# A change to a kernel

A Trainium2 kernel in raw Bass. Each change is traced through the code before it is run; then its result is given, and at the end why.

## The inputs

From the reference program:

~~~python
D_MODEL = 1024
BATCH = 1
SEQ = 256
DEPTH = 2
BRANCH_WIDTH = D_MODEL // 2
N_BRANCHES = 4
ATT_HEADS = 8
ATT_KV_HEADS = 2
ATT_HEAD_DIM = BRANCH_WIDTH // ATT_HEADS
ROT_DIM = ATT_HEAD_DIM // 4
ROPE_THETA = 500000.0
IDX_HEADS = 4
IDX_HEAD_DIM = 64
INDEX_TOPK = 256
Q_BLOCK = 128
RWKV_HEAD = 64
RWKV_HEADS = BRANCH_WIDTH // RWKV_HEAD
RWKV_DECAY_LORA = 32
RWKV_A_LORA = 32
RWKV_GATE_LORA = 96
RWKV_GN_EPS = 64e-5
POOL_WINDOWS = (2, 4, 8, 16)
POOL_GROUPS = len(POOL_WINDOWS)
POOL_GROUP_DIM = BRANCH_WIDTH // POOL_GROUPS
RET_HEADS = 8
RET_KEY_DIM = BRANCH_WIDTH // 2 // RET_HEADS
RET_VALUE_DIM = BRANCH_WIDTH // RET_HEADS
RET_CHUNK = 128
RET_THETA = 10000.0
RET_GN_EPS = 1e-6
D_FF = 4 * D_MODEL
NORM_EPS = 1e-5
A_COLS = (ATT_HEADS * ATT_HEAD_DIM, ATT_KV_HEADS * ATT_HEAD_DIM, ATT_KV_HEADS * ATT_HEAD_DIM,
          IDX_HEADS * IDX_HEAD_DIM, IDX_HEAD_DIM, IDX_HEADS)
C_COLS = (BRANCH_WIDTH,)
N_A = sum(A_COLS)
N_B = sum(B_COLS)
N_C = sum(C_COLS)
def setup_inputs(seed=0):
    out = dict(first_inputs(seed))
    for name, value in second_inputs(seed + 1).items():
        if name != "x":
            out[name + "_2"] = value
    return out
def setup_inputs(seed=0):
    import zlib
    import numpy as np
    out = dict(_drawn_inputs(seed))
    spreads = {}
    factors = {'rwkv_w2': 2.946,
     'rwkv_a0': 2.865,
     'rwkv_k_k': 2.706,
     'norm_mix_2': 6.007,
     'norm_ffn_2': 4.68,
     'gdn_a_log_2': 3.624,
     'gdn_o_norm_2': 8.0,
     'mla_q_norm_2': 8.0,
     'mla_kv_norm_2': 8.0,
     'final_norm_2': 2.958}
    for name, (base, spread) in spreads.items():
        noise = np.random.default_rng([zlib.crc32(name.encode()), seed]).standard_normal(out[name].shape)
        drawn = base * np.exp(spread * noise) if base else spread * noise
        out[name] = jnp.asarray(drawn.astype(out[name].dtype))
    for name, factor in factors.items():
        out[name] = (out[name] * factor).astype(out[name].dtype)
    return out
~~~

## The kernel

This version passes the check below. Parts that the changes do not touch are left out, as marked.

~~~python
from collections import defaultdict
from contextlib import ExitStack
from itertools import islice
import numpy as np
import concourse.bass as bass
from concourse import mybir
F32 = mybir.dt.float32
F32R = mybir.dt.float32r
U32 = mybir.dt.uint32
I32 = mybir.dt.int32
ALU = mybir.AluOpType
ACT = mybir.ActivationFunctionType
AX = mybir.AxisListType
P = 128
S = 256
TT = S // P
D = 1024
KD = D // P
DEPTH = 2
# ... lines 20 to 27 left out
NKEY = 128
PH, PK = 8, 16
EARLY, EARLY_ROUTER = 32, 24
STAGING = 4
FULL_AT = {1: 0, 2: 1, 3: 2, 5: 3, 6: 4, 7: 5}
FULL = 96
RING = 8
BANKS = 3
# ... lines 36 to 54 left out
    for base in range(0, P, period):
# ... lines 56 to 125 left out
def positive(n):
    return not isinstance(n, int) or n > 0
def two_stacks(nc, io, out):
    ctx = ExitStack()
    with ctx:
        sems = {}
        def sem(name):
            if name not in sems:
                sems[name] = ctx.enter_context(nc.semaphore(name))
            return sems[name]
# ... lines 136 to 140 left out
        def rounded(name, over, first, shape):
            t = nc.alloc_sbuf_tensor_at(name, shape, F32R, offset=address[over] + 4 * first)
            return t[(slice(None),) * len(shape)]
        arena = sb("arena", [P, 32768])
        ring = sb("ring", [P, RING, 1024])
        xT = sb("xT", [P, KD, S])
        hT = sb("hT", [P, KD, S])
# ... lines 148 to 153 left out
        mod = sb("mod", [P, DEPTH, MOD])
        cond = sb("cond", [P, 8])
        small = sb("small", [P, 128])
        early_g = vec[:, 0:2, :].rearrange("p a b -> p (a b)")
        gelu = tab[:, 0, :, :]
        w_high, w_low = rounded("w_high", "wT", 0, [P, 2, S]), rounded("w_low", "tab", 0, [P, 2, S])
# ... lines 160 to 166 stand in the diff
            return cst[:, at:at + n]
        def area(at, *dims):
            n = int(np.prod(dims))
            v = arena[:, at:at + n]
# ... lines 171 to 181 left out
        def vcol(tile, rows, name, j=0):
            return vec[:, tile, rows[name][0] + j:rows[name][0] + j + 1]
        units = []
        tiles = {}
        stage_units = {}
        def unit_of(src, rows, k, n, dup=1):
            return [(rows, k, n * d, n, src, n * dup) for d in range(dup)]
# ... lines 189 to 193 left out
        for l in range(DEPTH):
            w = io["w_in"][l]
# ... lines 196 to 200 left out
            for name, src, r in (("w2", "rwkv_w2", 32), ("a2", "rwkv_a2", 32), ("g2", "rwkv_g2", 96)):
                for j in range(4):
                    tile((name, l, j), [unit_of(io[src][l, :, P * j:P * j + P].rearrange("(k p) n -> p k n", p=r),
# ... lines 204 to 218 left out
            for j in range(4):
                tile(("pool", l, j), [unit_of(io["pool_w"][l, j].rearrange("(k p) n -> p k n", p=P), P, 1, P)], P)
# ... lines 221 to 391 left out
        hidden_high = rounded("hidden_high", "arena", 25856, [P, KD, S])
# ... lines 393 to 450 left out
        gates = arena[:, :].rearrange("p (t e) -> p t e", e=NKEY)
        one_d = uT[:, 0, :].rearrange("p (b t e) -> p b t e", b=2, t=4)
        one_p = uT[:, 1, :].rearrange("p (b t e) -> p b t e", b=2, t=4)
        moe_t = area(0, TT, D)
        out_t = area(0, TT, D)
# ... lines 456 to 496 left out
            out += [(q_t[:, j, :], ("q", l, j), "rot_att") for j in range(4)]
            out += [(qi_t[:, j, :], ("qi", l, j), "rot_att") for j in range(2)]
            return out + [(ki_t[:, 0, :], ("ki", l), "rot_att")]
        def ret_rope(l):
# ... lines 501 to 506 stand in the diff
            return ring[:, 4, (n % STAGING) * S:(n % STAGING) * S + S]
        def beside_conv():
            return [("z", j) for j in range(4)] + [(name, j) for name in ("mq", "mk", "mv") for j in range(4)]
        def moba_rope():
# ... lines 511 to 514 left out
        def dsa_jobs():
            out = []
            for i in range(TT):
                for h in range(8):
                    r, g, q, ns = slice(64 * (h % 2), 64 * (h % 2) + 64), h // 4, slice(i * P, i * P + P), P * (i + 1)
                    out.append(dict(scores=[(q_t[r, h // 2, q], k_t[r, g, 0:ns])], ns=ns, scale=64 ** -0.5,
                                    bias=selbias[:, i, 0:ns], values=[v_t[:, g, t, :] for t in range(i + 1)],
                                    rows=r, dest=oA[r, h // 2, q]))
# ... lines 523 to 525 left out
        def moba_jobs():
            out = []
            for h in range(4):
                for i in range(TT):
                    q, ns = slice(i * P, i * P + P), P * (i + 1)
                    out.append(dict(scores=[(mq_t[:, h, q], mk_t[:, h, 0:ns])], ns=ns, scale=128 ** -0.5,
                                    bias=causal_bias(i), values=[mv_t[:, h, t, :] for t in range(i + 1)],
                                    rows=slice(0, P), dest=mix_t[:, 4 + h, q]))
# ... lines 534 to 543 left out
        def mla_jobs():
            out = []
            for h in range(8):
                for i in range(TT):
                    q, ns = slice(i * P, i * P + P), P * (i + 1)
                    out.append(dict(scores=[(qn_t[:, h, q], kn_t[:, h, 0:ns]), (qr_t[:, h // 2, q], kr2_t[:, h % 2, 0:ns])],
                                    ns=ns, scale=192 ** -0.5, bias=causal_bias(i),
                                    values=[lv_t[:, h, t, :] for t in range(i + 1)],
                                    rows=slice(0, P), dest=mix_t[:, h, q], projected=[("kn", h), ("lv", h)]))
            return out
        SETUP = DEPTH * (12 + len(SHIFTED) + 3) + 7
# ... lines 555 to 569 left out
        def vector_rows(eng, i, spec, name, src):
            at, n = spec[name]
            eng.dma_start(rows_in[at:at + n, i, 0:src.shape[-1]], src).then_inc(sem("setup_in"), 16)
        def matrix(src):
            return src.rearrange("(a b) -> a b", b=P)
        def layer_rows(eng, l):
# ... lines 576 to 579 left out
            for name, c0, n in SHIFTED:
                src = io["rwkv_mu"][l:l + 1, c0:c0 + n]
# ... lines 582 to 594 left out
        def _(eng):
# ... lines 596 to 602 left out
            def stream(label, moving, tokens=False, width=S):
# ... lines 604 to 608 left out
                for u in range(count):
                    m = use(label)
                    rows, k, _, _, _, w = units[m][0]
# ... lines 612 to 621 left out
                    ins.then_inc(sem("unit_done"), 1)
            def stream_split(label, high, low, ready=(None, None)):
# ... lines 624 to 627 left out
                for u in range(count):
# ... lines 629 to 633 left out
                    for part, (w, x) in enumerate(((wl, high), (wh, low), (wh, high))):
                        for i in range(k):
                            if part < 2 and ready[part]:
                                eng.wait_ge(sem(ready[part]), pe.next(ready[part]))
# ... lines 638 to 640 left out
                    ins.then_inc(sem("unit_done"), 1)
# ... lines 642 to 646 left out
                tile_ready("h_ready", KD * (norms[0] - 1) + i + 1)
# ... lines 648 to 677 left out
            def raw_tiles(labels, raw, width, square_in):
                base = KD * raws[0]
                raws[0] += 1
                for a, label in enumerate(labels):
# ... lines 682 to 693 left out
                    ins.then_inc(sem("unit_done"), 1)
            def raw_columns(labels, raw, bank):
# ... lines 696 to 704 left out
                for k in range(KD):
                    square_sum(square, k, KD, bank)
                    tile_ready("raw_ready", base + k + 1)
                    for b, wv in views:
                        ins = eng.matmul(PB[b][:, 0:S + 1], wv[:, k, :], raw[:, k, :], start=(k == 0), stop=(k == KD - 1))
                        if k == KD - 1:
                            ins.then_inc(sem("unit_done"), 1)
# ... lines 712 to 967 left out
            def experts(l):
# ... lines 969 to 971 left out
                for j in range(4):
# ... lines 973 to 976 left out
                    for a in range(4):
                        ins = eng.transpose(PB[t % BANKS][:, a * P:a * P + P], slot_view(m, P, 4, P)[:, a, :], C("ident"))
                    ins.then_inc(sem("unit_done"), 1)
# ... lines 980 to 997 left out
                for tt in range(TT):
                    for i in range(3):
                        ins = eng.transpose(PB[i][:, tt * P:tt * P + P], pick_t[:, i, tt, :], C("ident"))
                ins.then_inc(sem("pickT_mm"), 1)
# ... lines 1002 to 1008 stand in the diff
                if k % 4 == 3:
                    ins.then_inc(sem("u_turned"), 1)
            def early_score(l, n, k):
                if k == 0:
                    eng.wait_ge(sem("uH_ready"), 2 * n + 2 + 2 * NKEY * l)
                    if positive(n - 1 + NKEY * l):
                        eng.wait_ge(sem("gelu_done"), n - 1 + NKEY * l)
                ins = eng.matmul(PB[6 + n % 2][:, 0:S], early_uT(n, k, k + 1), hT[:, k, :], start=(k == 0), stop=(k == KD - 1))
                if k == KD - 1:
                    ins.then_inc(sem("exp_mm"), 1)
            def gate_matrices(l):
                base = 64 * l
                def group(n):
# ... lines 1022 to 1029 left out
                    ins.then_inc(sem("gate_mm"), 1)
                for n in range(EARLY_ROUTER, EARLY):
                    for k in range(KD):
                        group(8 * (n - EARLY_ROUTER) + k)
                        early_score(l, n, k)
                        if n + 1 < EARLY:
                            early_turn(l, n + 1, k)
# ... lines 1037 to 1051 stand in the diff
                    if positive(i * 6 + (f + fbase - 1)):
# ... lines 1053 to 1058 stand in the diff
                def combine(i, j, first=False, last=False):
                    b = j % 2
                    eng.wait_ge(sem("wL_ready"), i * 8 + (j + 1 + base))
                    for q in range(2):
# ... lines 1063 to 1066 left out
                            ps = PB[2 * tt + q][:, :]
                            eng.matmul(ps, w_low[:, b, t], v_high[:, d], start=first, stop=False)
                            eng.matmul(ps, w_high[:, b, t], v_low[:, j % 4, d], start=False, stop=False)
                            ins = eng.matmul(ps, w_high[:, b, t], v_high[:, d], start=False, stop=last)
# ... lines 1071 to 1083 stand in the diff
                eight(15)
                combine(15, 7, last=True)
                for k in range(KD):
                    if k % 4 == 0:
                        eng.wait_ge(sem("experts0_ev"), pe.next("experts0_ev"))
                        eng.wait_ge(sem("experts1_ev"), pe.next("experts1_ev"))
                    for tt in range(TT):
                        ins = eng.transpose(PB[4 + k // 2][:, (k % 2) * S + tt * P:(k % 2) * S + tt * P + P],
                                            moe_t[:, tt, k * P:k * P + P], C("ident"))
                    if k % 2:
                        ins.then_inc(sem("moe_mm"), 1)
            def gdn(l, fill):
# ... lines 1096 to 1111 left out
                for b in range(8):
                    ins = eng.transpose(PB[6 + b // 4][:, (b % 4) * P:(b % 4) * P + P], gcols[:, b, :], C("ident"))
# ... lines 1114 to 1116 left out
                for b in range(8):
# ... lines 1118 to 1124 left out
                    eng.transpose(ps[:, S:384], gk[:, h, q], C("ident"))
                    eng.transpose(ps[:, 384:512], gv[:, h, q], C("ident")).then_inc(sem("gdn_products"), 1)
                    if b in GDN_TOKENS:
                        projects(1)
                for b in range(8):
# ... lines 1130 to 1133 left out
                    eng.transpose(ps[:, 0:P], MT[:, b, :], C("ident"))
                    eng.transpose(ps[:, P:S], qk_t[:, b, :], C("ident")).then_inc(sem("gdn_products"), 1)
# ... lines 1136 to 1202 left out
            def mix_ended(bank, wv):
                for i in range(4):
                    ins = eng.matmul(PB[bank][:, 0:S], wv[:, i, :], mix_t[:, i, :], start=False, stop=(i == 3))
                ins.then_inc(sem("unit_done"), 1)
# ... lines 1207 to 1301 left out
        def _(eng):
            act = Counts()
            copied = [0]
            def evac(label, dest, func=ACT.Copy, **kw):
# ... lines 1306 to 1308 left out
                eng.wait_ge(sem("unit_done"), last_unit(label))
                src = PB[t % BANKS][0:n, 0:S]
                if len(dest.shape) == 3:
                    n = dest.shape[2]
                    src = PB[t % BANKS][:, 0:S].rearrange("p (a b) -> p a b", b=P)[:, :, 0:n]
                if dest.shape[-1] == 1:
                    src = PB[t % BANKS][:, 0:1]
                if dest.shape[-1] == 512:
                    src = PB[t % BANKS][:, :]
# ... lines 1318 to 1320 left out
                eng.activation(dest, src, func, **kw).then_inc(sem(done), 1)
# ... lines 1322 to 1326 left out
            def raw_of(k, raw, gains):
                eng.activation(raw[:, k, 0:S], xT[:, k, :], ACT.Copy, scale=gains[:, k:k + 1]).then_inc(sem("raw_ready"), 1)
# ... lines 1329 to 1338 left out
                    eng.activation(hT[:, k, :], hT[:, k, :], ACT.Identity, bias=mod[:, l, at:at + 1]).then_inc(sem("h_ready"), 1)
# ... lines 1340 to 1374 left out
            def attention_parts(jobs, moba=False):
# ... lines 1376 to 1380 left out
                def columns(j):
# ... lines 1382 to 1385 left out
                    eng.activation(probsT[:, j % 2, 0:job["ns"]], turn_bank(j, moba)[:, 0:job["ns"]],
                                   ACT.Copy).then_inc(sem("pT_ready"), 1)
                def outputs(j):
                    job = jobs[j]
                    eng.wait_ge(sem("pv_mm"), act.next("pv_mm"))
                    eng.activation(job["dest"], turn_bank(j, moba)[job["rows"], 256:384],
                                   ACT.Copy).then_inc(sem("pv_out"), 1)
# ... lines 1393 to 1405 left out
            def inverse(blocks, fill=iter(())):
                for n in range(5):
                    for g in range(blocks // 4):
                        eng.wait_ge(sem("sq_mm"), act.next("sq_mm"))
                        if n < 4:
                            eng.activation(MS[:, 4 * g:4 * g + 4, :].rearrange("p a b -> p (a b)"), PB[4 + 2 * g][:, :],
                                           ACT.Copy).then_inc(sem("sq_ev"), 1)
# ... lines 1413 to 1436 left out
            def retention(l, fill):
                for h in range(8):
                    r = slice(64 * (h % 2), 64 * (h % 2) + 64)
                    eng.wait_ge(sem("ret_out_mm"), act.next("ret_out_mm"))
                    eng.activation(oD[r, h // 2, :], PB[4 + h % 2][r, 0:S], ACT.Copy).then_inc(sem("ret_out_ev"), 1)
# ... lines 1442 to 1444 left out
            def rwkv(l, fill):
                for half in range(2):
                    for label in islice(fill, FILL_PLACED[half]):
                        projected(label)
                    for b in range(8):
                        eng.wait_ge(sem("block_mm"), act.next("block_mm"))
                        eng.activation(TOK[:, b, :, :].rearrange("p a b -> p (a b)"), PB[5 + 2 * (b % 2)][:, 0:384],
                                       ACT.Copy).then_inc(sem("tok_ev"), 1)
                    inverse(8, fill)
                    for c in range(2):
# ... lines 1455 to 1457 left out
                        eng.activation(US.rearrange("p a b -> p (a b)"), PB[5][:, :], ACT.Copy).then_inc(sem("u_ev"), 1)
# ... lines 1459 to 1472 left out
            def rounded_hidden(norm, high):
                for k in range(KD):
                    eng.wait_ge(sem("h_ready"), KD * norm + k + 1)
                    eng.activation(high[:, k, :], hT[:, k, :], ACT.Copy).then_inc(sem("hidden_high"), 1)
            high_made = [0]
            def weights_high(label, ahead=HIGH - 1):
                end = min(split_end(label) + ahead, split_end(last_in_parts(label)))
                for q in range(high_made[0], end):
# ... lines 1481 to 1483 left out
                    if q >= HIGH:
                        eng.wait_ge(sem("unit_done"), split_units[q - HIGH] + 1)
                    eng.activation(high_of(n)[:, 0:size], ring[:, n % RING, 0:size],
                                   ACT.Copy).then_inc(sem("weight_high"), 1)
# ... lines 1488 to 1506 left out
            def gdn(fill):
# ... lines 1508 to 1552 left out
                for b in range(8):
                    eng.wait_ge(sem("uw_mm"), act.next("uw_mm"))
                    eng.activation(uw_t[:, b, :], PB[4 + b % 4][:, 0:S], ACT.Copy).then_inc(sem("uw_ev"), 1)
                exps, columns, outputs = attention_parts(moba_jobs(), moba=True)
                for c in range(4):
# ... lines 1558 to 1563 left out
                    ins = eng.activation(mix_t[:, 0:4, CH * c:CH * c + CH],
                                         PB[5][:, 0:S].rearrange("p (a b) -> p a b", b=CH), ACT.Copy)
# ... lines 1566 to 1577 left out
            def experts(l):
# ... lines 1579 to 1586 left out
                for tt in range(TT):
                    for b in range(4):
                        eng.wait_ge(sem("key_mm"), act.next("key_mm"))
                        eng.activation(key_t[:, tt, 4 * b:4 * b + 4, :].rearrange("p a b -> p (a b)"), PB[4 + b][:, :],
                                       ACT.Copy).then_inc(sem("key_ev"), 1)
                for q in range(2):
                    early_columns(l, 0, q)
                for n in range(EARLY_ROUTER):
                    for q in range(2):
                        early_columns(l, n + 1, q)
                    early_gelu(l, n)
                    if n == EARLY_ROUTER - 4:
                        eng.wait_ge(sem("gate_logits"), act.next("gate_logits"))
                        eng.activation(cv, cv, ACT.Exp).then_inc(sem("gate_exp"), 1)
                eng.wait_ge(sem("pickT_mm"), act.next("pickT_mm"))
# ... lines 1602 to 1609 stand in the diff
                    eng.wait_ge(sem("exp_mm"), n - 1 + NKEY * l)
                eng.activation(early_uT(n, 4 * q, 4 * q + 4), PB[4 + q][:, :], ACT.Copy).then_inc(sem("uH_ready"), 1)
            def early_gelu(l, n):
                eng.wait_ge(sem("exp_mm"), n + 1 + NKEY * l)
                if n >= STAGING:
                    eng.wait_ge(sem(f"e_stored{n % STAGING}"), 16 * (n // STAGING + EARLY // STAGING * l))
                eng.activation(staging(n), PB[6 + n % 2][:, 0:S], ACT.Gelu).then_inc(sem("gelu_done"), 1)
            def gate_matrices(l):
                base = 64 * l
                for n in range(EARLY_ROUTER, EARLY):
                    for k in range(KD):
                        g = 8 * (n - EARLY_ROUTER) + k
                        eng.wait_ge(sem("gate_mm"), g + (1 + base))
# ... lines 1623 to 1633 stand in the diff
                        eng.wait_ge(sem("u_turned"), i * 12 + (2 * f + 2 * fbase + q + 1))
                        eng.activation(u_parts[:, 0, d], PB[4 + q][:, :], ACT.Copy).then_inc(sem("uH_ready"), 1)
                def activate(i, j):
                    b = j % 2
                    if j in FULL_AT:
                        eng.wait_ge(sem("exp_mm"), i * 6 + (FULL_AT[j] + 1 + fbase))
                    if positive(i * 16 + (2 * j - 2 + 2 * base)):
                        eng.wait_ge(sem("v_free"), i * 16 + (2 * j - 2 + 2 * base))
                    if j in FULL_AT:
                        eng.activation(gelu[:, b, :], PB[6 + FULL_AT[j] % 2][:, 0:S], ACT.Gelu).then_inc(sem("gelu_done"), 1)
                    eng.wait_ge(sem("weighed"), i * 8 + (j + 1 + base))
                    eng.activation(w_high[:, b, :], gelu[:, b, :], ACT.Copy).then_inc(sem("wH_ready"), 1)
                    eng.wait_ge(sem(f"v_full{j % 4}"), i * 32 + (16 * (j // 4 + 1) + 512 * l))
                    for q in range(2):
                        d = slice(q * 512, q * 512 + 512)
                        if positive(i * 16 + (2 * j + q - 1 + 2 * base)):
                            eng.wait_ge(sem("v_free"), i * 16 + (2 * j + q - 1 + 2 * base))
# ... lines 1651 to 1659 stand in the diff
                eight(15)
                eng.wait_ge(sem("v_free"), 2 * (base + NKEY))
                for q in range(2):
                    eng.activation(moe_t[:, 0, q * 512:q * 512 + 512], PB[q][:, :], ACT.Copy).then_inc(sem("experts0_ev"), 1)
# ... lines 1664 to 1669 left out
            eng.activation(vec[:, :, :].rearrange("p a b -> p (a b)"), PB[6][:, :], ACT.Copy).then_inc(sem("vec_ready"), 1)
            for l in range(DEPTH):
# ... lines 1672 to 1703 left out
                for j in range(DFF // P):
# ... lines 1705 to 1714 left out
                    eng.activation(up_high[:, j, :], up_t[:, j, :], ACT.Copy).then_inc(sem("up_high"), 1)
# ... lines 1716 to 1755 left out
            for q in range(2):
                eng.wait_ge(sem("out_mm"), act.next("out_mm"))
                eng.activation(out_t[:, 0, q * 512:q * 512 + 512], PB[q][:, :], ACT.Copy).then_inc(sem("out_ready"), 1)
        @block.gpsimd
        def _(eng):
# ... lines 1761 to 1777 left out
            def load_mod(l, i):
# ... lines 1779 to 1781 left out
                eng.dma_start(mod_w[0][:, i % 2, :], io["mod_w_2"][layer][P * k:P * k + P, 1024 * g:1024 * g + 1024]).then_inc(
                    sem(f"mod_in{i % 2}"), 16)
            def means(l):
                n = S + 16
                for g in range(4):
                    copied_out(("pc", l, g))
                    src = pc_t[:, g, :]
                    for k in range(g + 1):
                        dst = (pool_a, pool_b)[k % 2][:, 0, :]
                        lo, d = 2 ** (k + 1) - 1, 2 ** k
                        tt_(dst[:, lo:n], src[:, lo:n], src[:, lo - d:n - d], ALU.add).then_inc(sem("pool_step"), 1)
                        eng.wait_ge(sem("pool_step"), pool.next("pool_step"))
                        src = dst
                    x = pc_t[:, g, 16:n]
                    ts_(pooled[:, g, :], src[:, 16:n], 2.0 ** -(g + 1), None, ALU.mult).then_inc(sem("pool_step"), 1)
                    eng.wait_ge(sem("pool_step"), pool.next("pool_step"))
                    tt_(pooled[:, g, :], pooled[:, g, :], x, ALU.subtract).then_inc(sem("pool_step"), 1)
                    eng.wait_ge(sem("pool_step"), pool.next("pool_step"))
                    first = C("pool_first")[:, 16 * g:16 * g + 16]
                    tt_(pooled[:, g, 0:16], src[:, 16:32], first, ALU.mult).then_inc(sem("pool_step"), 1)
# ... lines 1802 to 1806 left out
            def gate_rows(l):
                base = 64 * l
                eng.wait_ge(sem("pickT_ev"), l + 1)
                for n in range(64):
                    b = n % 2
                    if n >= 2:
                        eng.wait_ge(sem("pool_rows"), n - 1 + base)
                        eng.wait_ge(sem("gate_mm"), n - 1 + base)
# ... lines 1815 to 1818 left out
            for l in range(DEPTH):
                eng.wait_ge(sem("h_ready"), KD * (2 * l + 1))
# ... lines 1821 to 1826 left out
                eng.dma_start(decay_t, io["decay"].rearrange("p (a b) -> p a b", b=384)).then_inc(sem("decay_in"), 16)
                for b in (2, 0, 3):
                    gated(l, b)
            eng.wait_ge(sem("h_ready"), 5 * KD)
            for i, name in enumerate(("gdn_a_log_2", "gdn_dt_bias_2")):
                eng.dma_start(ab_t[:, 0, 4 * i:4 * i + 4], io[name].to_broadcast([P, 4])).then_inc(sem("decay_in"), 16)
            for l in range(DEPTH):
                gate_rows(l)
        @block.sync
        def _(eng):
            sp = Counts()
            def table(dst, src):
                eng.dma_start(dst, src).then_inc(sem("tables_in"), 16)
            loaded = [0]
            def load_mod(l, i):
# ... lines 1842 to 1846 left out
                eng.dma_start(mod_w[1][:, i % 2, :], io["mod_w_2"][layer][P * k:P * k + P, 1024 * g:1024 * g + 1024]).then_inc(
                    sem(f"mod_full{i % 2}"), 16)
            def load_units(end):
                for n in range(loaded[0], end):
                    l, q = mlp_at.get(n, (0, 0))
# ... lines 1852 to 1856 left out
                    if n - RING + 1 > 0:
                        eng.wait_ge(sem("unit_done"), n - RING + 1)
                    for rows, k, at, width, src, total in units[n]:
                        eng.dma_start(slot_view(n, rows, k, total)[:, :, at:at + width], src).then_inc(
                            sem(f"w_full{n % RING}"), 16)
                loaded[0] = max(loaded[0], end)
            def early_loads(l):
                def store(n):
# ... lines 1865 to 1871 stand in the diff
                    eng.dma_start(ring[:, n % 2, :], io["peer_u_2"][l][e * P:e * P + P, :]).then_inc(sem(f"u_full{n % 2}"), 16)
                    if n >= 4:
                        store(n - 4)
                store(EARLY - 4)
                store(EARLY - 3)
                for f in range(2):
                    eng.wait_ge(sem("u_turned"), 2 * (EARLY - 1 + f) + 2 * NKEY * l)
                    u_load(l, 0, f + 1, f)
                store(EARLY - 2)
# ... lines 1881 to 1887 stand in the diff
            def load_experts(l):
                base, fbase = NKEY * l, NKEY * l + EARLY
                def eight(i):
                    start = isinstance(i, int) and i == 0
                    for j in range(8):
                        if j in FULL_AT:
                            if not (start and j <= 2):
                                eng.wait_ge(sem("u_turned"), i * 12 + (2 * FULL_AT[j] - 2 + 2 * fbase))
                                u_load(l, i, j, FULL_AT[j])
                        else:
                            if positive(i * 8 + (j - 3 + base)):
                                eng.wait_ge(sem("weighed"), i * 8 + (j - 3 + base))
                            if start and j == 0:
                                for b in range(STAGING):
                                    eng.wait_ge(sem(f"e_stored{b}"), 16 * (EARLY // STAGING) * (l + 1))
                            eng.dma_start(early_g, early_d[rows_from(i, j // 4, 2), :]).then_inc(sem("early_full"), 16)
                        if positive(i * 16 + (2 * j - 6 + 2 * base)):
                            eng.wait_ge(sem("v_free"), i * 16 + (2 * j - 6 + 2 * base))
                        eng.dma_start(ring[:, 2 + j % 4, :], io["peer_v_2"][l][rows_from(i, j), :]).then_inc(
                            sem(f"v_full{j % 4}"), 16)
                early_loads(l)
                eng.wait_ge(sem("exp_mm"), NKEY * l + EARLY)
# ... lines 1910 to 1912 left out
                eng.wait_ge(sem("u_turned"), 2 * NKEY * (l + 1))
                eng.wait_ge(sem("v_free"), 2 * NKEY * (l + 1))
            eng.dma_start(cst[:, 0:FIRST_CONSTS], io["consts"][:, 0:FIRST_CONSTS]).then_inc(sem("x_in"), 16)
            for tt in range(TT):
                eng.dma_start(x_in[:, tt, :], io["x"][0, tt * P:tt * P + P, :]).then_inc(sem("x_in"), 16)
# ... lines 1918 to 1921 left out
            for i, name in enumerate(("positions", "positions_2")):
                table(ipos[:, i, :], io[name].to_broadcast([P, S]))
            table(cst[:, FIRST_CONSTS:], io["consts"][:, FIRST_CONSTS:])
            for l in range(DEPTH):
                load_units(stage_units[l])
                load_experts(l)
            for q in range(2):
                d = slice(q * 512, q * 512 + 512)
                eng.wait_ge(sem("out_ready"), q + 1)
                eng.wait_ge(sem("experts1_ev"), 2 * DEPTH + q + 1)
# ... lines 1932 to 1934 left out
        def _(eng):
# ... lines 1936 to 1980 left out
            def gains(l, which, raw):
                rows = VEC2[("norm_mix", "norm_ffn")[which] + str(l)][0]
                scale = mod[:, l, 24 * which + 8:24 * which + 16]
                stt_(gains_m, scale, 1.0, vec[:, 2, rows:rows + 8], ALU.add, ALU.mult).then_inc(sem("dve_step"), 1)
# ... lines 1985 to 1987 left out
            def raw_out(label, dest, relu=False):
                t = tiles[label][0]
                ps, col = PB[t % BANKS], small[:, 44:45]
                eng.wait_ge(sem("unit_done"), last_unit(label))
# ... lines 1992 to 2002 left out
            def two_norms():
                fg = VEC3["final_norm_g"][0]
                eng.wait_ge(sem("ss_ready"), dve.next("ss_ready"))
                ts_(rstd2, PB[4][:, 0:S], 1.0 / D, 1e-5, ALU.mult, ALU.add).then_inc(sem("dve_step"), 1)
                eng.wait_ge(sem("dve_step"), dve.next("dve_step"))
                stt_(rstd, rstd2, 1e-6 * D, PB[5][:, 0:S], ALU.mult, ALU.add).then_inc(sem("ss_read"), 1)
# ... lines 2009 to 2041 left out
            def indexer(l):
                copied_out(("wi", l))
                a, w = idx[:, 0, :], work[:, 0, :]
                for i in range(TT):
# ... lines 2046 to 2059 left out
                    src = a
                    for n in range(TOPK // 8):
                        eng.max(m8, src[:, 0:ns]).then_inc(sem("dve_step"), 1)
                        eng.wait_ge(sem("dve_step"), dve.next("dve_step"))
                        if n < TOPK // 8 - 1:
                            eng.match_replace(w[:, 0:ns], m8, src[:, 0:ns], TAKEN).then_inc(sem("dve_step"), 1)
                            eng.wait_ge(sem("dve_step"), dve.next("dve_step"))
                            src = w
# ... lines 2068 to 2213 left out
            def rwkv(l):
# ... lines 2215 to 2219 left out
                for half in range(2):
                    def part(x, r):
# ... lines 2222 to 2242 left out
                        tt_(INV[:, b, :], MS[:, b, :], C("ident"), ALU.add).then_inc(sem("block_ev"), 1)
# ... lines 2244 to 2271 left out
            def shift(label):
                kind, l, j = label
                t, _, _, n = tiles[label]
                to = shifted[kind[1:]][0:n, j, 1:S]
# ... lines 2276 to 2313 left out
            def split_hidden(high=hidden_high, low=h_low):
                for k in range(KD):
                    eng.wait_ge(sem("hidden_high"), dve.next("hidden_high"))
                    tt_(low[:, k, :], hT[:, k, :], high[:, k, :].bitcast(F32), ALU.subtract).then_inc(sem("hidden_split"), 1)
# ... lines 2318 to 2342 left out
            def gdn():
# ... lines 2344 to 2359 left out
                eng.wait_ge(sem("decay_in"), 16 * (DEPTH + 2))
# ... lines 2361 to 2392 left out
                tt_(eg_t[:, 1, :, :], gl_t[:, :, 4:8], gl_t[:, :, 0:4], ALU.subtract).then_inc(sem("gdn_scalar_in"), 1)
# ... lines 2394 to 2422 left out
                for b in range(8):
# ... lines 2424 to 2427 left out
                    tt_(INV[:, b, :], ps[:, 0:P], C("ident"), ALU.add).then_inc(sem("gdn_tr"), 1)
# ... lines 2429 to 2435 left out
                for c in range(4):
# ... lines 2437 to 2439 left out
                    tt_(vn_t[r], u, PB[4][r, :].rearrange("p (a b) -> p a b", b=P), ALU.subtract).then_inc(sem("gv_ev"), 1)
# ... lines 2441 to 2490 left out
            def logits(t):
# ... lines 2492 to 2494 left out
                tt_(cv[:, t, :, :], cv[:, t, :, :], esum[:, 0, t, :].unsqueeze(2).to_broadcast([P, 8, 16]),
                    ALU.subtract).then_inc(sem(done), 1)
# ... lines 2497 to 2547 left out
            def gate_rows(l):
                base = 64 * l
                eng.wait_ge(sem("pickT_ev"), dve.next("pickT_ev"))
                for n in range(64):
                    b, two = n % 2, slice(n * 4, n * 4 + 2)
                    if n >= 2:
                        eng.wait_ge(sem("one_rows"), n - 1 + base)
                        eng.wait_ge(sem("gate_mm"), n - 1 + base)
                    tt_(one_p[:, b, 0:2, :], C("iota").unsqueeze(1).to_broadcast([P, 2, NKEY]),
                        selT[:, 1, two].unsqueeze(2).to_broadcast([P, 2, NKEY]), ALU.is_equal)
                    for j in range(4):
                        at = slice(n * 4 + j, n * 4 + j + 1)
                        ins = ts_(one_d[:, b, j, :], C("iota"), selT[:, 0, at], selT[:, 2, at], ALU.is_equal, ALU.mult)
# ... lines 2561 to 2566 stand in the diff
                        eng.wait_ge(sem("uH_ready"), i * 12 + (2 * f + 2 * fbase + q + 1))
                        tt_(u_parts[:, 1, d], PB[4 + q][:, :], u_parts[:, 0, d].bitcast(F32), ALU.subtract).then_inc(sem("uL_ready"), 1)
                def weigh(i, j):
                    b = j % 2
                    e = i * 8 + j
                    col = slice(e, e + 1) if isinstance(e, int) else bass.ds(e, 1)
                    w = gelu[:, b, :]
                    if j in FULL_AT:
                        eng.wait_ge(sem("gelu_done"), i * 6 + (FULL_AT[j] + 1 + fbase))
                        active = w
                    else:
                        eng.wait_ge(sem("early_full"), i * 32 + (16 * (j // 4 + 1) + 512 * l))
                        if positive(i * 16 + (2 * j - 2 + 2 * base)):
# ... lines 2580 to 2583 left out
                    tt_(w_low[:, b, :], w, w_high[:, b, :].bitcast(F32), ALU.subtract).then_inc(sem("wL_ready"), 1)
                    for q in range(2):
                        d = slice(q * 512, q * 512 + 512)
                        eng.wait_ge(sem("vH_ready"), i * 16 + (2 * j + q + 1 + 2 * base))
# ... lines 2588 to 2599 stand in the diff
                    eight(i)
                eight(15)
                eng.wait_ge(sem("v_free"), 2 * (base + NKEY))
                for q in range(2):
# ... lines 2604 to 2619 left out
            for l in range(DEPTH):
                inv_norm(D, 1e-5)
# ... lines 2622 to 2626 left out
                scaled(hT, vec[:, l, 0:8], "h_ready")
# ... lines 2628 to 2660 left out
                for j in range(DFF // P):
# ... lines 2662 to 2669 left out
                    tt_(up_low[:, j, :], up_t[:, j, :], up_high[:, j, :].bitcast(F32), ALU.subtract).then_inc(sem("up_split"), 1)
# ... lines 2671 to 2719 left out
def kernel(**inputs):
# ... lines 2721 to 2725 left out
    arrays, io = {}, {}
# ... lines 2727 to 2729 left out
    for name, a in laid_out.items():
        arrays[f"in_{name}"] = a
        io[name] = nc.dram_tensor(f"in_{name}", a.shape, _mybir.dt.from_np(a.dtype), kind="ExternalInput").ap()
# ... lines 2733 to 2735 left out
~~~

## The check

Each version is built for the chip and then run in the instruction-level simulator with its race detector on. The run must end, and the outputs must be finite and agree with the reference within bounds. A version can fail by a data race, a semaphore race, a deadlock, NaN or inf, wrong values, a read of memory that it has not written, or a refusal by the build. The simulator fills memory that was never written with NaN and refuses most reads of bytes that still belong to an earlier tile.

## Change 1, to the kernel above

~~~diff
--- before.py
+++ after.py
@@ -160,7 +160,8 @@
         u_parts = rounded("u_parts", "uT", 0, [P, 2, 1024])
         v_high = rounded("v_high", "selT", 0, [P, 1024])
         v_low = rounded("v_low", "ring", 2 * 1024, [P, 4, 1024])
-        h_high, h_low = rounded("h_high", "ring", 6 * 1024, [P, KD, S]), rounded("h_low", "hT", 0, [P, KD, S])
+        h_turned = ring[:, 6:8, :].rearrange("p b (k s) -> p (b k) s", s=S)
+        h_high, h_low = rounded("h_high", "hT", 0, [P, KD, S]), rounded("h_low", "ring", 6 * 1024, [P, KD, S])
         PB = [ctx.enter_context(nc.psum_tensor(f"bank{i}", [P, 512], F32)) for i in range(8)]
         def C(name):
             at, n = CONST_AT[name]
@@ -501,6 +502,14 @@
             return ([(rq_t[:, j, :], ("rq", l, j), "rot_ret") for j in range(2)]
                     + [(rk_t[:, j, :], ("rk", l, j), "rot_ret") for j in range(2)])
         early_d = nc.dram_tensor("early_scores", (EARLY * P, S), F32).ap()
+        QUADS, RUN = 4, D // 4
+        FULL_LOAD = 16 * QUADS
+        U_SLOT = 16 * (EARLY // 2) + FULL_LOAD * (FULL // 2)
+        H_PARTS = 4
+        def hidden_part(x, n):
+            return x[:, 2 * n:2 * n + 2, :]
+        def blocks_of(f, q):
+            return ring[:, f % 2, :].rearrange("p (e k j) -> p k e j", e=QUADS, j=32)[:, 4 * q:4 * q + 4]
         def early_uT(n, first, end):
             return ring[:, 2 + n % 2, first * P:end * P]
         def staging(n):
@@ -1002,7 +1011,7 @@
                 eng.wait_ge(sem("pickT_ev"), pe.next("pickT_ev"))
             def early_turn(l, n, k):
                 if k == 0:
-                    eng.wait_ge(sem(f"u_full{n % 2}"), 16 * (n // 2 + 1) + 1024 * l)
+                    eng.wait_ge(sem(f"u_full{n % 2}"), 16 * (n // 2 + 1) + U_SLOT * l)
                 if k % 4 == 0 and positive(2 * n - 1 + k // 4 + 2 * NKEY * l):
                     eng.wait_ge(sem("uH_ready"), 2 * n - 1 + k // 4 + 2 * NKEY * l)
                 ins = eng.transpose(PB[4 + k // 4][:, (k % 4) * P:(k % 4) * P + P], ring[:, n % 2, k * P:k * P + P], C("ident"))
@@ -1037,15 +1046,6 @@
                 eng.wait_ge(sem("gate_ev"), base + 64)
             def expert_tiles(l):
                 base, fbase, lbase = NKEY * l, NKEY * l + EARLY, FULL * l
-                def turn(i, f):
-                    eng.wait_ge(sem(f"u_full{f % 2}"), i * 48 + (16 * (f // 2 + 1 + EARLY // 2) + 1024 * l))
-                    for q in range(2):
-                        if positive(i * 12 + (2 * f + 2 * lbase + q - 1)):
-                            eng.wait_ge(sem("uL_ready"), i * 12 + (2 * f + 2 * lbase + q - 1))
-                        for k in range(4):
-                            ins = eng.transpose(PB[4 + q][:, k * P:k * P + P],
-                                                ring[:, f % 2, (4 * q + k) * P:(4 * q + k) * P + P], C("ident"))
-                        ins.then_inc(sem("u_turned"), 1)
                 def score(i, f):
                     b = f % 2
                     eng.wait_ge(sem("uL_ready"), i * 12 + (2 * f + 2 + 2 * lbase))
@@ -1053,6 +1053,8 @@
                         eng.wait_ge(sem("gelu_done"), i * 6 + (f + fbase - 1))
                     products = [(part, moving, k) for part, moving in ((1, h_high), (0, h_low), (0, h_high)) for k in range(KD)]
                     for n, (part, moving, k) in enumerate(products):
+                        if isinstance(i, int) and i == 0 and f == 0 and n < 2 * KD and k % 2 == 0:
+                            eng.wait_ge(sem("h_split" if moving is h_low else "hH_ready"), H_PARTS * l + k // 2 + 1)
                         ins = eng.matmul(PB[6 + b][:, 0:S], u_parts[:, part, k * P:k * P + P], moving[:, k, :],
                                          start=(n == 0), stop=(n == len(products) - 1))
                     ins.then_inc(sem("exp_mm"), 1)
@@ -1071,13 +1073,10 @@
                         ins.then_inc(sem("v_free"), 1)
                 def eight(i):
                     for j in range(8):
-                        if j + 1 in FULL_AT:
-                            turn(i, FULL_AT[j + 1])
                         if j in FULL_AT:
                             score(i, FULL_AT[j])
                         if j or not isinstance(i, int) or i:
                             combine(i, j - 1, first=isinstance(i, int) and i == 0 and j == 1)
-                eng.wait_ge(sem("h_split"), l + 1)
                 eight(0)
                 with eng.Fori(1, 15) as i:
                     eight(i)
@@ -1602,8 +1601,6 @@
                 for i in range(3):
                     ins = eng.activation(selT[:, i, :], PB[i][:, 0:S], ACT.Copy)
                 ins.then_inc(sem("pickT_ev"), 1)
-                eng.wait_ge(sem("unit_done"), stage_units[l])
-                eng.activation(h_high, hT, ACT.Copy).then_inc(sem("hH_ready"), 1)
             def early_columns(l, n, q):
                 eng.wait_ge(sem("u_turned"), 2 * n + q + 1 + 2 * NKEY * l)
                 if n >= 2:
@@ -1623,11 +1620,14 @@
                         eng.activation(arena[:, g * 512:g * 512 + 512], PB[g % 2][:, :], ACT.Copy).then_inc(sem("gate_ev"), 1)
                         if k % 4 == 3 and n + 1 < EARLY:
                             early_columns(l, n + 1, k // 4)
-                    early_gelu(l, n)
+                    if n + 1 < EARLY:
+                        early_gelu(l, n)
             def expert_tiles(l):
                 base, fbase = NKEY * l, NKEY * l + EARLY
                 def u_high(i, f):
-                    if positive(i * 6 + (f + fbase)):
+                    if isinstance(i, int) and i == 0 and f == 0:
+                        eng.wait_ge(sem("gate_mm"), 64 * (l + 1))
+                    else:
                         eng.wait_ge(sem("exp_mm"), i * 6 + (f + fbase))
                     for q in range(2):
                         d = slice(q * 512, q * 512 + 512)
@@ -1651,9 +1651,15 @@
                         eng.activation(v_high[:, d], ring[:, 2 + j % 4, d], ACT.Copy).then_inc(sem("vH_ready"), 1)
                 def eight(i):
                     for j in range(8):
-                        if j + 1 in FULL_AT:
+                        if j + 1 in FULL_AT and not (isinstance(i, int) and i == 0 and j == 0):
                             u_high(i, FULL_AT[j + 1])
                         activate(i, j)
+                u_high(0, 0)
+                eng.wait_ge(sem("h_turned"), 256 * (l + 1))
+                eng.wait_ge(sem("exp_mm"), NKEY * l + EARLY)
+                for n in range(H_PARTS):
+                    eng.activation(hidden_part(h_high, n), hidden_part(h_turned, n), ACT.Copy).then_inc(sem("hH_ready"), 1)
+                early_gelu(l, EARLY - 1)
                 eight(0)
                 with eng.Fori(1, 15) as i:
                     eight(i)
@@ -1865,7 +1871,12 @@
                     eng.wait_ge(sem("gelu_done"), n + 1 + NKEY * l)
                     eng.dma_start(early_d[n * P:n * P + P, :], staging(n)).then_inc(sem(f"e_stored{n % STAGING}"), 16)
                 eng.wait_ge(sem("unit_done"), loaded[0])
+                eng.wait_ge(sem("h_ready"), KD * (2 * DEPTH + 2 * l + 2))
                 for n in range(EARLY):
+                    if 4 <= n < 20:
+                        a, m = (n - 4) // 4, n % 4
+                        eng.dma_start(h_turned[32 * a:32 * a + 32, m:KD:4, :],
+                                      hT[32 * m:32 * m + 32, 2 * a:2 * a + 2, :]).then_inc(sem("h_turned"), 16)
                     if n >= 2:
                         eng.wait_ge(sem("u_turned"), 2 * n - 2 + 2 * NKEY * l)
                     e = 4 * n
@@ -1881,7 +1892,10 @@
                 store(EARLY - 1)
             def u_load(l, i, j, f):
                 rows = slice(j * P, j * P + P) if isinstance(i, int) and i == 0 else rows_from(i, j)
-                eng.dma_start(ring[:, f % 2, :], io["peer_u_2"][l][rows, :]).then_inc(sem(f"u_full{f % 2}"), 16)
+                for a in range(QUADS):
+                    to = ring[32 * a:32 * a + 32, f % 2, :].rearrange("p (e c) -> p e c", c=RUN)
+                    src = io["peer_u_2"][l][rows, RUN * a:RUN * a + RUN].rearrange("(e i) c -> i e c", e=QUADS)
+                    eng.dma_start(to, src).then_inc(sem(f"u_full{f % 2}"), 16)
             def rows_from(i, j, count=8):
                 first = i * (count * P) + j * P
                 return slice(first, first + P) if isinstance(first, int) else bass.ds(first, P)
@@ -2561,6 +2575,11 @@
                     ins.then_inc(sem("one_rows"), 1)
             def expert_tiles(l):
                 base, fbase = NKEY * l, NKEY * l + EARLY
+                def turn(i, f):
+                    eng.wait_ge(sem(f"u_full{f % 2}"), i * (3 * FULL_LOAD) + (FULL_LOAD * (f // 2 + 1) + 16 * (EARLY // 2) + U_SLOT * l))
+                    for q in range(2):
+                        eng.transpose(PB[4 + q][:, :].rearrange("p (k e j) -> p k e j", e=QUADS, j=32),
+                                      blocks_of(f, q)).then_inc(sem("u_turned"), 1)
                 def u_low(i, f):
                     for q in range(2):
                         d = slice(q * 512, q * 512 + 512)
@@ -2588,12 +2607,19 @@
                         tt_(v_low[:, j % 4, d], ring[:, 2 + j % 4, d], v_high[:, d].bitcast(F32), ALU.subtract).then_inc(sem("vL_ready"), 1)
                 def eight(i):
                     for j in range(8):
-                        if j + 1 in FULL_AT:
-                            u_low(i, FULL_AT[j + 1])
+                        f = FULL_AT.get(j + 1)
+                        if f is not None and not (isinstance(i, int) and i == 0 and f == 0):
+                            u_low(i, f)
                         weigh(i, j)
-                eng.wait_ge(sem("hH_ready"), l + 1)
-                eng.wait_ge(sem("exp_mm"), NKEY * l + EARLY)
-                tt_(h_low, hT, h_high.bitcast(F32), ALU.subtract).then_inc(sem("h_split"), 1)
+                        if f is not None and not (isinstance(i, int) and i == 15 and f == 5):
+                            turn(i, f + 1)
+                eng.wait_ge(sem("uH_ready"), 2 * (base + EARLY))
+                turn(0, 0)
+                u_low(0, 0)
+                for n in range(H_PARTS):
+                    eng.wait_ge(sem("hH_ready"), H_PARTS * l + n + 1)
+                    tt_(hidden_part(h_low, n), hidden_part(h_turned, n), hidden_part(h_high, n).bitcast(F32),
+                        ALU.subtract).then_inc(sem("h_split"), 1)
                 eng.wait_ge(sem("gate_ev"), 64 * (l + 1))
                 eight(0)
                 with eng.Fori(1, 15) as i:
~~~

### Trace

1. Hunks in order.
- Views: `h_turned` is new, an F32 view of ring slots 6 and 7. `h_high` moves over `hT`, `h_low` over ring 6 and 7.
- Constants: `FULL_LOAD` = 64, `U_SLOT` = 256 + 64·48 = 3328, `H_PARTS` = 4, `hidden_part`, `blocks_of` (ring slot f%2).
- PE `early_turn`: the `u_full` layer stride becomes 3328.
- PE `turn` is removed, with its waits on `u_full` and `uL_ready`.
- PE `score(0,0)`: waits on `hH_ready` and `h_split` per part; the old `h_split` wait goes.
- ACT: the old `h_high` copy goes; `early_gelu(l,31)` moves later; `u_high(0,0)` is pulled ahead and waits on `gate_mm`; four copies `h_turned` to `h_high`.
- SP: wait on `h_ready`; 16 SBUF-to-SBUF DMAs `hT` to `h_turned`; `u_load` becomes four DMAs.
- DVE: new `turn` transposes ring 0/1 into `PB[4]`, `PB[5]`; new order in `eight`; `h_low` in four parts.

2. Layout. Does the 32×32 form give the right product? DMA a puts `u[32e+i, 256a+c]` at partition 32a+i, column 256e+c. `blocks_of` splits that column as e·256+32k+j. The Trainium skill, "VectorE: DVE Perf Modes", says the DVE transposes 32×32 blocks only, so partition 32a+j, column 128k+32e+i receives `u[32e+i, 256a+32k+j]`. The moving operand then needs feature 256a+32k+j at partition 32a+j, block k. The DMA writes `h_turned[32a+j, m+4t]` from `hT[32m+j, 2a+t]`, feature 256a+128t+32m+j, and k = m+4t gives 32k = 32m+128t. The two agree. For n = 4..19, a = 0..3 and m = n%4 cover all 16 pairs, 16·16 = 256 on `h_turned`, which is the value ACT waits for.

3. Operand legality. Input in SBUF, output fp32 in PSUM, both [128,4,4,32]: three free dims, 512 elements, one bank. The DVE may write 4-byte dtypes to PSUM. The same skill table names SBUF as the destination of the DVE transpose; whether the builder takes a PSUM output or a 4-D pattern, the Trainium skill does not say. This stays an open risk, with no printed line that decides it.

4. `u_full` counts. The early loads give 16 per slot, 256. DVE `turn(i,f)` waits 192i + 64(f//2+1) + 256. f=0: 320; i=0, f=2: 384; `turn(0,6)`: 512 on slot 0, equal to `turn(1,0)` = 192+64+256 = 512. Last, `turn(15,5)`: 2880+192+256 = 3328 = `U_SLOT`. Each wait is the full total of four DMAs. The next load on that slot waits `u_turned` ≥ 12i+2f−2+2·fbase, the end of `turn(f−2)`, which stands behind that very wait. So no later increments can fill it, and the DVE's read of the slot is over before the overwrite.

5. `u_turned` changes producer. PE gives 64 in the early phase, then DVE 192. DVE increments first after `uH_ready` ≥ 64, which follows ACT's wait `u_turned` ≥ 64 in `early_columns(31,1)`. That same wait frees `PB[4]`, `PB[5]` for `turn(0,0)`. The turn count is 1 + 16·6 − 1 = 96, total 256 per layer, as `2 * NKEY`.

6. DVE order in `eight(0)`: j=0: `weigh(0,0)`, `turn(0,1)`; j=1: `u_low(0,1)`, `weigh(0,1)`, `turn(0,2)`; j=3 and j=7: `weigh` only; j=6: `u_low(0,5)`, `weigh`, `turn(0,6)`; then i=1, j=0: `u_low(1,0)`, `weigh(1,0)`, `turn(1,1)`.

7. Is `PB[4+q]` free when `turn(f+1)` writes it? ACT's read in `u_high(f)` increments `uH_ready`, and `u_low(f)` waits on it earlier in the DVE stream, which closes the ACT side. The DVE's own read is `tt_(u_parts[:, 1, d], PB[4 + q]...)` with `.then_inc(sem("uL_ready"))`. The removed PE `turn` waited on `uL_ready`; the new one does not. Between the read and the write stands `weigh`, with `gelu_done` or `early_full` waits and `vH_ready` waits. At j=1, `weigh(0,1)` waits `gelu_done` ≥ 33, from `activate(0,1)`, behind `exp_mm` ≥ 33, which is `score(0,0)` and covers `uL_ready` ≥ 2 only, not `u_low(0,1)` (values 3, 4). `vH_ready` for j=1 comes from ACT, behind `v_free` ≥ 1 and 2, from `combine(0,0)`. PE runs `score(0,0)`, `combine(0,0)`, `score(0,1)`, so `combine(0,0)` precedes the `uL_ready` ≥ 4 wait. That route misses too.

8. One more route lies inside `weigh`. ACT waits `weighed` ≥ j+1 and increments `wH_ready`; `tt_(w_low, w, w_high...)` reads `w_high`, so the DVE must wait for it. That increment of `weighed` comes from a DVE instruction issued after `u_low(f)`, and it fires at completion. The Trainium skill, "PSUM — Partial Sum Buffer", states that the VectorE queue is strict FIFO and that engine-attached updates fire on completion; its warning concerns trailing nops. The chain `u_low` → `weighed` → `wH_ready` → `turn` therefore puts a completed later DVE instruction between read and overwrite. Lines 2580 to 2583, which hold the DVE's increment of `weighed` and its wait on `wH_ready`, are left out; ACT's printed `weighed` wait and `wH_ready` increment are the visible half.

9. `u_parts` over `uT`. `u_high(0,0)` overwrites `one_d`; its wait `gate_mm` ≥ 64 covers PE's reads, and through them the DVE and Pool writes. Early scores read ring 2/3, not `uT`. Later `u_high` waits `exp_mm` as before; i=1, f=0 waits 38, the end of `score(0,5)`. `u_low` inherits this through `uH_ready`.

10. `h_high` over `hT`. Among the readers of `hT`: the 16 DMAs (closed by `h_turned` ≥ 256) and the early scores (`exp_mm` ≥ 32). `h_low` is computed in place on `h_turned`, each part behind `hH_ready`, which ACT raises after reading that part. PE waits `hH_ready` 1..4 at n = 0,2,4,6 and `h_split` 1..4 at n = 8..14; n ≥ 16 needs none. Ring 6/7 before the DMAs: `unit_done` ≥ `loaded[0]`. `h_ready` ≥ 48 for l=0 and 64 for l=1 fits the printed `5 * KD` for the mixer norm. The next layer's weight loads into ring 6/7 follow `v_free` ≥ 256.

11. Moved `early_gelu(31)` reads `PB[7]` and raises `gelu_done` to 32. `score(0,0)` writes `PB[6]` behind `gelu_done` ≥ 31; `score(0,1)` writes `PB[7]` behind ≥ 32. Both hold.

12. Cycles. SP issues `u_load` f=0 after `u_turned` ≥ 62 and f=1 after ≥ 64, both before `store(31)`. DVE `turn(0,0)` needs the f=0 load and `uH_ready` ≥ 64; ACT `u_high(0,0)` needs `u_turned` ≥ 65, 66, then reaches `early_gelu(31)`, which releases SP. In the loop `turn(f+1)` needs a load waiting on `turn(f−1)`, already done, and SP's earlier `v_free` waits lag by three experts. ACT `u_high(f+1)` follows `activate(j)`, which the DVE's `weigh(j)` needed before the turn. No cycle appears.

13. Bank overlap. ACT reads `PB[4]` after value 2f+1 while the DVE writes `PB[5]`; `u_low` reads `PB[4]` while ACT reads `PB[5]`. Different banks. The final `moe_mm` transposes follow `experts*_ev`.

14. Weighing. Layout, counts and cross-engine orders all close. The riskiest new access is the DVE transpose overwriting `PB[4+q]` without the old `uL_ready` wait; it rests on the `weighed`/`wH_ready` round trip in `weigh`. Second comes a refusal of the PSUM-destination transpose. Neither is established by the printed lines, so the forecast is a pass, with a data race the likeliest alternative.

Verdict before the run: it passes the check (chance of passing: 60 in 100).

### Result

The version failed with a data race.

~~~text
RaceCondition: Single-core race (core 0)
WRITE(h_low_55) without proper synchronization with prior op READ(weight_low_57) which is PE instruction #1786, but this WRITE is only synchronized with PE instructions through #1777.
Prior Instruction I-2418 :  PE Matmult wait:S[hidden_high]>=9 out=[dt.float32@bank2_set:[[512, 128], [1, 256]]] in=[dt.float32r@hidden_high_58_set:[[2048, 128], [1, 256]], dt.float32r@weight_low_57_set+6144:[[8192, 128], [1, 128]]] start_tensor_calc=True stop_tensor_calc=False tile_size=(128, 128) tile_position=(0, 0) 
Current Instruction I-23331 : DVE TensorTensor wait:S[hidden_high]>=9 out=[dt.float32r@h_low_55_set:[[2048, 128], [1, 256]]] in=[dt.float32@hT_set:[[2048, 128], [1, 256]], dt.float32@hidden_high_58_set:[[2048, 128], [1, 256]]] op=AluOpType.subtract  update:S[hidden_split]++1
~~~

## Trying a fix

The message names the DVE subtract in `split_hidden`, which raises `hidden_split` and writes `h_low_55`. Its default is `low=h_low`. Before the change `h_low` lay over `hT`, so that subtract worked in place. The new definition puts `h_low` at `ring` offset 6 * 1024, and this shared helper followed it. Offset 6144 of `weight_low_57` is the same slot 6: PE instruction #1786 reads weights there, while the DVE is ordered only after PE #1777. The view `weight_low` is left out and likely covers the ring. A repair has to keep the general `h_low` over `hT` and give only the experts the swapped pair. An alias does this; changing the helper's default alone would leave likely left-out PE readers of `h_low` on the ring. The score, ACT copy and DVE split take the aliases.

~~~diff
--- before.py
+++ after.py
@@ -162,5 +162,6 @@
         v_low = rounded("v_low", "ring", 2 * 1024, [P, 4, 1024])
         h_turned = ring[:, 6:8, :].rearrange("p b (k s) -> p (b k) s", s=S)
-        h_high, h_low = rounded("h_high", "hT", 0, [P, KD, S]), rounded("h_low", "ring", 6 * 1024, [P, KD, S])
+        h_high, h_low = rounded("h_high", "ring", 6 * 1024, [P, KD, S]), rounded("h_low", "hT", 0, [P, KD, S])
+        expert_high, expert_low = h_low, h_high
         PB = [ctx.enter_context(nc.psum_tensor(f"bank{i}", [P, 512], F32)) for i in range(8)]
         def C(name):
@@ -1052,8 +1053,8 @@
                     if positive(i * 6 + (f + fbase - 1)):
                         eng.wait_ge(sem("gelu_done"), i * 6 + (f + fbase - 1))
-                    products = [(part, moving, k) for part, moving in ((1, h_high), (0, h_low), (0, h_high)) for k in range(KD)]
+                    products = [(part, moving, k) for part, moving in ((1, expert_high), (0, expert_low), (0, expert_high)) for k in range(KD)]
                     for n, (part, moving, k) in enumerate(products):
                         if isinstance(i, int) and i == 0 and f == 0 and n < 2 * KD and k % 2 == 0:
-                            eng.wait_ge(sem("h_split" if moving is h_low else "hH_ready"), H_PARTS * l + k // 2 + 1)
+                            eng.wait_ge(sem("h_split" if moving is expert_low else "hH_ready"), H_PARTS * l + k // 2 + 1)
                         ins = eng.matmul(PB[6 + b][:, 0:S], u_parts[:, part, k * P:k * P + P], moving[:, k, :],
                                          start=(n == 0), stop=(n == len(products) - 1))
@@ -1659,5 +1660,5 @@
                 eng.wait_ge(sem("exp_mm"), NKEY * l + EARLY)
                 for n in range(H_PARTS):
-                    eng.activation(hidden_part(h_high, n), hidden_part(h_turned, n), ACT.Copy).then_inc(sem("hH_ready"), 1)
+                    eng.activation(hidden_part(expert_high, n), hidden_part(h_turned, n), ACT.Copy).then_inc(sem("hH_ready"), 1)
                 early_gelu(l, EARLY - 1)
                 eight(0)
@@ -2619,5 +2620,5 @@
                 for n in range(H_PARTS):
                     eng.wait_ge(sem("hH_ready"), H_PARTS * l + n + 1)
-                    tt_(hidden_part(h_low, n), hidden_part(h_turned, n), hidden_part(h_high, n).bitcast(F32),
+                    tt_(hidden_part(expert_low, n), hidden_part(h_turned, n), hidden_part(expert_high, n).bitcast(F32),
                         ALU.subtract).then_inc(sem("h_split"), 1)
                 eng.wait_ge(sem("gate_ev"), 64 * (l + 1))
~~~

`split_hidden` again writes over `hT` and leaves ring slots 6 and 7 to the weights, as in the passing version, for left-out users too. The experts keep the turned layout, with their high part over `hT` and low part over the ring. No tensor and no count is added. The remaining risk is a second fault in the expert phase, which the first failure hid: the DVE transpose into PSUM, or a turn order that left-out waits decide. Chance of passing: 77 in 100.

The patched version passed the check.

The run confirms that the race is gone and that the expert phase also passes the check; the patched version was not run on a chip. The patch cures the fault and gives up no part of the change, since the experts keep the turned layout, the four parts and the swapped memory. That `weight_low` covers the ring, and that left-out PE lines read `h_low`, were guesses at left-out lines, marked as likely. No hunk was tested alone.

## Why change 1 failed

The deciding rule comes from the code: a ring slot belongs to its weights until the PE has used them. `load_units` refills one only after `unit_done` ≥ `n - RING + 1`, and any other writer of the slot needs an equal order behind the PE's reads. `split_hidden` has only the `hidden_high` wait in print. In the kernel before the change it needed no order against the ring: it wrote in place over `hT`, after ACT's copy of that block raised `hidden_high`. A chip would be harmed too (not run): weights that the PE still has to read can be overwritten.

The trace in hindsight. No step visited `split_hidden`. Step 1 recorded "`h_low` over ring 6 and 7", and step 10 closed that memory with "Ring 6/7 before the DMAs: `unit_done` ≥ `loaded[0]`". That wait guards only the expert phase. The trace treated the users of `h_low` in the diff as all of them. A search of the printed code for the name gives `low=h_low` as a default argument, while `load_units` and `weights_high` show the slots `n % RING` holding weights. Step 14's "cross-engine orders all close" therefore did not hold.

The counts in steps 2, 4, 5 and 10 recount correctly (256, 3328, 96, 48 and 64). The two risks of step 14, the DVE transpose into `PB[4 + q]` and the dropped `uL_ready` wait, both stand in the patched version; the simulator accepts them, and on a chip they are not run.

To carry over. When a change moves an existing named view onto other memory, search the whole kernel for that name, default arguments included, and check what the new bytes hold in each phase where the name is written.
